# Strassen-Winograd input projection (fourth right-hand combination) and the per-head query/key operands of the mLSTM stage

A Trainium2 kernel in Tile, reviewed for correctness before it was run.

## The reference

~~~python
import jax, jax.numpy as jnp
from jax import lax
import numpy as np
D_MODEL = 1024
BATCH = 1
SEQ = 1024
DEPTH = 1
N_MEM = 256
D_MIX = D_MODEL
ML_HEADS = 4
ML_DH = D_MIX // 2 // ML_HEADS
ML_W = ML_HEADS * ML_DH
ML_CHUNK = 64
CONV_W = 4
FX_HEADS = 8
FX_DH = (D_MIX - ML_W) // FX_HEADS
FX_W = FX_HEADS * FX_DH
Q_BLOCK = 128
X_HEADS = 4
X_DH = D_MODEL // X_HEADS
D_FF = 4 * D_MODEL
EPS = 1e-6
IN_SIZES = (2 * ML_W, ML_W, ML_W, ML_HEADS, ML_HEADS, FX_W, FX_W, FX_W, FX_HEADS)
IN_COLS = 4 * ML_W + 2 * ML_HEADS + 3 * FX_W + FX_HEADS
kernel_name = "hymba_mlstm_fox_hybrid"
def rmsnorm(x, g):
    xf = x.astype(jnp.float32)
    y = xf * lax.rsqrt(jnp.mean(xf * xf, axis=-1, keepdims=True) + EPS)
    return (y * g.astype(jnp.float32)).astype(x.dtype)
def causal_conv(u, w, b):
    S = u.shape[1]
    up = jnp.pad(u, ((0, 0), (CONV_W - 1, 0), (0, 0)))
    out = b
    for j in range(CONV_W):
        out = out + up[:, j:j + S] * w[j]
    return out
def mlstm_chunkwise(q, k, v, ig, lf):
    B, S, H, dh = q.shape
    nc = S // ML_CHUNK
    k = k * (dh ** -0.5)
    def to_chunks(t):
        t = t.reshape((B, nc, ML_CHUNK) + t.shape[2:])
        return jnp.moveaxis(t, (1, 3), (0, 2))
    causal = jnp.tril(jnp.ones((ML_CHUNK, ML_CHUNK), dtype=bool))
    def body(carry, xs):
        C, n, m = carry
        qc, kc, vc, ic, fc = xs
        b = jnp.cumsum(fc, axis=-1)
        g = b[..., -1]
        dmat = b[..., :, None] - b[..., None, :] + ic[..., None, :]
        dmat = jnp.where(causal, dmat, -jnp.inf)
        m_inter = b + m[..., None]
        m_t = jnp.maximum(m_inter, jnp.max(dmat, axis=-1))
        scores = jnp.einsum('bhtd,bhsd->bhts', qc, kc) * jnp.exp(dmat - m_t[..., None])
        inter = jnp.exp(m_inter - m_t)
        num = (jnp.einsum('bhts,bhsd->bhtd', scores, vc)
               + inter[..., None] * jnp.einsum('bhed,bhtd->bhte', C, qc))
        den = scores.sum(-1) + inter * jnp.einsum('bhd,bhtd->bht', n, qc)
        h = num / jnp.maximum(jnp.abs(den), jnp.exp(-m_t))[..., None]
        a = g[..., None] - b + ic
        m_new = jnp.maximum(g + m, jnp.max(a, axis=-1))
        decay = jnp.exp(g + m - m_new)
        wa = jnp.exp(a - m_new[..., None])
        C_new = decay[..., None, None] * C + jnp.einsum('bhs,bhse,bhsd->bhed', wa, vc, kc)
        n_new = decay[..., None] * n + jnp.einsum('bhs,bhsd->bhd', wa, kc)
        return (C_new, n_new, m_new), h
    init = (jnp.zeros((B, H, dh, dh), jnp.float32), jnp.zeros((B, H, dh), jnp.float32),
            jnp.zeros((B, H), jnp.float32))
    _, hs = lax.scan(body, init, (to_chunks(q), to_chunks(k), to_chunks(v), to_chunks(ig), to_chunks(lf)))
    hs = jnp.moveaxis(hs, (0, 2), (1, 3))
    return hs.reshape(B, S, H, dh)
def forgetting_attention(q, k, v, lf):
    B, S, H, dh = q.shape
    nb = S // Q_BLOCK
    cT = jnp.cumsum(lf, axis=1).transpose(0, 2, 1)
    qb = q.reshape(B, nb, Q_BLOCK, H, dh).transpose(1, 0, 2, 3, 4)
    cb = cT.reshape(B, H, nb, Q_BLOCK).transpose(2, 0, 1, 3)
    kpos = jnp.arange(S)
    scale = dh ** -0.5
    def block(args):
        qi, ci, blk = args
        qpos = blk * Q_BLOCK + jnp.arange(Q_BLOCK)
        s = jnp.einsum('bqhd,bkhd->bhqk', qi, k, preferred_element_type=jnp.float32) * scale
        s = s + (ci[..., :, None] - cT[..., None, :])
        s = jnp.where(qpos[:, None] >= kpos[None, :], s, -jnp.inf)
        p = jax.nn.softmax(s, axis=-1)
        return jnp.einsum('bhqk,bkhd->bqhd', p.astype(v.dtype), v)
    out = lax.map(block, (qb, cb, jnp.arange(nb)))
    return out.transpose(1, 0, 2, 3, 4).reshape(B, S, H, dh)
def cross_attention(h, memn, w_q, w_kv, w_o):
    B, S, D = h.shape
    M = memn.shape[1]
    q = (h @ w_q).reshape(B, S, X_HEADS, X_DH)
    k, v = jnp.split(memn @ w_kv, 2, axis=-1)
    k = k.reshape(B, M, X_HEADS, X_DH)
    v = v.reshape(B, M, X_HEADS, X_DH)
    s = jnp.einsum('bqhd,bmhd->bhqm', q, k, preferred_element_type=jnp.float32) * (X_DH ** -0.5)
    p = jax.nn.softmax(s, axis=-1)
    o = jnp.einsum('bhqm,bmhd->bqhd', p.astype(v.dtype), v).reshape(B, S, D)
    return o @ w_o
def setup_inputs(seed: int = 0) -> dict:
    key = jax.random.key(seed)
    ks = jax.random.split(key, 24)
    f32 = jnp.float32
    def w(k, shape, fan_in):
        return jax.random.normal(k, shape, f32) * (fan_in ** -0.5)
    def gain(k, shape):
        return 1.0 + 0.1 * jax.random.normal(k, shape, f32)
    def small(k, shape):
        return 0.01 * jax.random.normal(k, shape, f32)
    return {
        "x": jax.random.normal(ks[0], (BATCH, SEQ, D_MODEL), f32),
        "mem": jax.random.normal(ks[1], (BATCH, N_MEM, D_MODEL), f32),
        "ln1": gain(ks[2], (DEPTH, D_MODEL)),
        "w_in": w(ks[3], (DEPTH, D_MODEL, IN_COLS), D_MODEL),
        "ml_conv_w": w(ks[4], (DEPTH, CONV_W, 2 * ML_W), CONV_W),
        "ml_conv_b": small(ks[5], (DEPTH, 2 * ML_W)),
        "ml_b_i": small(ks[6], (DEPTH, ML_HEADS)),
        "ml_b_f": 3.0 + 0.1 * jax.random.normal(ks[7], (DEPTH, ML_HEADS), f32),
        "ml_norm": gain(ks[8], (DEPTH, ML_W)),
        "fx_b_f": 3.0 + 0.1 * jax.random.normal(ks[9], (DEPTH, FX_HEADS), f32),
        "w_out": w(ks[10], (DEPTH, D_MIX, D_MODEL), D_MIX),
        "ln_x": gain(ks[11], (DEPTH, D_MODEL)),
        "ln_mem": gain(ks[12], (DEPTH, D_MODEL)),
        "w_xq": w(ks[13], (DEPTH, D_MODEL, D_MODEL), D_MODEL),
        "w_xkv": w(ks[14], (DEPTH, D_MODEL, 2 * D_MODEL), D_MODEL),
        "w_xo": w(ks[15], (DEPTH, D_MODEL, D_MODEL), D_MODEL),
        "ln2": gain(ks[16], (DEPTH, D_MODEL)),
        "w_ff1": w(ks[17], (DEPTH, D_MODEL, D_FF), D_MODEL),
        "w_ff2": w(ks[18], (DEPTH, D_FF, D_MODEL), D_FF),
        "ln_f": gain(ks[19], (D_MODEL,)),
    }
def reference(x, mem, ln1, w_in, ml_conv_w, ml_conv_b, ml_b_i, ml_b_f, ml_norm, fx_b_f, w_out,
              ln_x, ln_mem, w_xq, w_xkv, w_xo, ln2, w_ff1, w_ff2, ln_f):
    B, S, _ = x.shape
    splits = [int(v) for v in np.cumsum(IN_SIZES)[:-1]]
    for l in range(DEPTH):
        h = rmsnorm(x, ln1[l])
        z = h @ w_in[l]
        ml_qk, ml_v, ml_o, ml_i, ml_f, fx_q, fx_k, fx_v, fx_f = jnp.split(z, splits, axis=-1)
        ml_qk = jax.nn.silu(causal_conv(ml_qk, ml_conv_w[l], ml_conv_b[l]))
        mq, mk = jnp.split(ml_qk.astype(jnp.float32), 2, axis=-1)
        mq = mq.reshape(B, S, ML_HEADS, ML_DH)
        mk = mk.reshape(B, S, ML_HEADS, ML_DH)
        mv = ml_v.astype(jnp.float32).reshape(B, S, ML_HEADS, ML_DH)
        ig = ml_i.astype(jnp.float32) + ml_b_i[l].astype(jnp.float32)
        lf = jax.nn.log_sigmoid(ml_f.astype(jnp.float32) + ml_b_f[l].astype(jnp.float32))
        mh = mlstm_chunkwise(mq, mk, mv, ig, lf)
        mh = mh * lax.rsqrt(jnp.mean(mh * mh, axis=-1, keepdims=True) + EPS)
        mh = mh * ml_norm[l].astype(jnp.float32).reshape(ML_HEADS, ML_DH)
        ml_out = (mh.reshape(B, S, ML_W) * jax.nn.sigmoid(ml_o.astype(jnp.float32))).astype(x.dtype)
        fq = fx_q.reshape(B, S, FX_HEADS, FX_DH)
        fk = fx_k.reshape(B, S, FX_HEADS, FX_DH)
        fv = fx_v.reshape(B, S, FX_HEADS, FX_DH)
        flf = jax.nn.log_sigmoid(fx_f.astype(jnp.float32) + fx_b_f[l].astype(jnp.float32))
        fx_out = forgetting_attention(fq, fk, fv, flf).reshape(B, S, FX_W)
        x = x + jnp.concatenate([ml_out, fx_out], axis=-1) @ w_out[l]
        x = x + cross_attention(rmsnorm(x, ln_x[l]), rmsnorm(mem, ln_mem[l]), w_xq[l], w_xkv[l], w_xo[l])
        u = jax.nn.relu(rmsnorm(x, ln2[l]) @ w_ff1[l])
        x = x + (u * u) @ w_ff2[l]
    return rmsnorm(x, ln_f)
_drawn_inputs = setup_inputs
def setup_inputs(seed=0):
    import zlib
    import numpy as np
    out = dict(_drawn_inputs(seed))
    spreads = {}
    factors = {'ml_conv_b': 8.0,
     'ml_b_i': 64.0,
     'ml_b_f': 30.192,
     'fx_b_f': 31.696,
     'ln_x': 5.23,
     'ln_mem': 3.704}
    for name, (base, spread) in spreads.items():
        noise = np.random.default_rng([zlib.crc32(name.encode()), seed]).standard_normal(out[name].shape)
        drawn = base * np.exp(spread * noise) if base else spread * noise
        out[name] = __import__('jax').numpy.asarray(drawn.astype(out[name].dtype))
    for name, factor in factors.items():
        out[name] = (out[name] * factor).astype(out[name].dtype)
    return out
~~~

## The kernel before

This version gave wrong values:

~~~text
output 0 (1, 1024, 1024): relative error 9.132e-01 (under 2e-2 is asked for); farthest at (0, 772, 89): -2.6608455181121826 for 3.094611883163452
~~~

Parts that the change does not touch are left out, as marked.

~~~python
from contextlib import ExitStack, contextmanager
import numpy as np
import concourse.bass as bass
import concourse.tile as tile
from concourse import mybir
from concourse._compat import with_exitstack
F32 = mybir.dt.float32
F32R = mybir.dt.float32r
AF = mybir.ActivationFunctionType
ALU = mybir.AluOpType
PSUM = bass.MemoryType.PSUM
DRAM = bass.MemoryType.DRAM
COMPUTE = (mybir.EngineType.PE, mybir.EngineType.Activation, mybir.EngineType.DVE, mybir.EngineType.Pool)
P = 128
T = 1024
TH = 512
D = 1024
KT = D // P
NM = 256
MLH = 4
FXH = 8
FXD = 64
XH = 4
DFF = 4096
KX = 1
CA, CB = {0: (2, 2), 1: (1, 2), 2: (1, 4)}[KX]
EPS = 1e-6
BIG = 1e30
# ... lines 29 to 35 left out
def hybrid_layer(ctx: ExitStack, tc: tile.TileContext, a: dict, out: bass.AP):
    nc = tc.nc
    v, s, g = nc.vector, nc.scalar, nc.gpsimd
    pool = ctx.enter_context(tc.tile_pool(name="sb", bufs=1))
    psum = ctx.enter_context(tc.tile_pool(name="ps", bufs=1, space=PSUM))
    dram = ctx.enter_context(tc.tile_pool(name="dr", bufs=1, space=DRAM))
# ... lines 42 to 45 left out
    def sb(tag, shape, bufs, dt=F32):
        return pool.tile(shape, dt, tag=tag, name=name(tag), bufs=bufs)
# ... lines 48 to 52 left out
    BUFS = dict(a=1, b=2, c=2, d=2, e=2, f=2, p=2, y=1)
# ... lines 54 to 62 left out
    PBUFS = dict(sc=3, mm=1, m2=1, tp=2, ov=1)
    def ps_tile(tag):
        return psum.tile([P, 512], F32, tag=tag, name=name(tag), bufs=PBUFS[tag])
# ... lines 66 to 77 left out
    def const(n, shape, dt=F32):
        return pool.tile(shape, dt, tag=n, name=n, bufs=1)
# ... lines 80 to 95 left out
    def split(hi, lo, src, scale=None):
# ... lines 97 to 99 left out
        else:
            s.activation(hi, src, AF.Copy, scale=scale)
            return v.scalar_tensor_tensor(out=lo, in0=src, scalar=scale, in1=hi.bitcast(F32), op0=ALU.mult, op1=ALU.subtract)
    def sub(out_, x, y, by=v):
        by.tensor_tensor(out=out_, in0=x, in1=y, op=ALU.subtract)
    spare = {}
    last_of = {}
    @contextmanager
    def in_order(engines=COMPUTE):
# ... lines 109 to 112 left out
        for i in traced[start:]:
            if i.engine not in engines:
                continue
            if i.engine in last_of:
                tc.add_manual_dep(
# ... lines 118 to 184 left out
    rowd = dram.tile([4, T], F32, name="rowd")
# ... lines 186 to 201 left out
    VEC = {}
# ... lines 203 to 207 left out
    kxd = dram.tile([XH, P, 2, 2, NM], F32, name="kxd")
    vxd = dram.tile([XH, P, 2, 2, NM], F32, name="vxd")
    hmd = dram.tile([P, 2, KT, NM], F32, name="hmd")
    rcol_m = const("rcol_m", [P, 2])
    def mem_prepare():
        acc = w2("b")
        for i in range(KT // 2):
# ... lines 215 to 223 left out
            for x in nc.cur_bb.bb.instructions[traced:]:
                if i > 1 and x.engine == mybir.EngineType.Activation:
                    tc.add_manual_dep(
# ... lines 227 to 238 left out
    mvd = dram.tile([MLH, P, 8, 2 * P], F32, name="mvd")
# ... lines 240 to 259 left out
    GC = 16
    WV = 256 + GC
# ... lines 262 to 283 left out
    GW = 12
# ... lines 285 to 350 left out
    rows = dram.tile([MLH, T], F32, name="rows")
    gcol = const("gcol", [P, 8, MLH])
    emc = const("emc", [P, 8, MLH])
    rels = dram.tile([MLH, TH], F32, name="rels")
    decay = dram.tile([2, 2, GW, T], F32, name="decay")
# ... lines 356 to 370 left out
        v.tensor_tensor_scan(out=run[0:MLH], data0=rel[0:MLH], data1=rel[0:MLH], initial=0.0, op0=ALU.max, op1=ALU.max)
        top = steps
        v.tensor_tensor(out=top[0:MLH], in0=cum[0:MLH], in1=run[0:MLH], op=ALU.add)
        neg = on
        v.tensor_scalar(out=neg[0:MLH], in0=run[0:MLH], scalar1=-1.0, scalar2=None, op0=ALU.mult)
        load(rows, neg[0:MLH])
        load(rels, rel[0:MLH, :TH])
    def gate_cols():
        for dst, src in ((gcol, rel), (emc, steps)):
            tps = ov_()
            for j in range(8):
                nc.tensor.transpose(tps[:, j * MLH : (j + 1) * MLH], src[0:MLH, j * P : (j + 1) * P], ident[:MLH, :MLH])
            s.activation(dst.rearrange("p a b -> p (a b)"), tps[:, : 8 * MLH], AF.Copy if dst is gcol else AF.Exp, scale=1.0 if dst is gcol else -1.0)
        cut = (w4(dt=F32R)[:GW], w4(dt=F32R)[:GW])
        for sign in range(2):
            split(cut[0], cut[1], cum, 1.0 - 2.0 * sign)
            for p_ in range(2):
                load(decay[sign, p_], cut[p_].bitcast(F32))
    def token_units(w_src, sink, c):
        ws = [both(weights(w_src[c, i]), lambda t: t.rearrange("p (k c) -> p k c", k=4)) for i in range(2)]
        for t in range(8):
            hf, tt = divmod(t, 4)
            ps = mm()[:, 0:256]
            for k in range(KT):
                x = both(h[hf], lambda z: z[:, k, tt * P : (tt + 1) * P])
                mm3(ps, x, both(ws[k // 4], lambda z: z[:, k % 4]), k == 0, k == KT - 1)
            sink(t, c, ps)
            yield
    kqd = dram.tile([MLH, 2, 2, P, T], F32, name="kqd")
    ogd = dram.tile([MLH, P, T], F32, name="ogd")
    def conv_silu(z, which, hd):
        n = MLH * which + hd
        y = w4()
        cw = VEC["conv_w"] + 4 * n
        s.activation(y, z[:, 0:T], AF.Identity, scale=vec[:, cw : cw + 1], bias=vec[:, VEC["conv_b"] + n : VEC["conv_b"] + n + 1])
        for j in range(1, 4):
            v.scalar_tensor_tensor(out=y, in0=z[:, j : j + T], scalar=vec[:, cw + j : cw + j + 1], in1=y, op0=ALU.mult, op1=ALU.add)
        t = z[:, 0:T]
        s.activation(t, y, AF.Tanh, scale=0.5)
        v.scalar_tensor_tensor(out=y, in0=t, scalar=1.0, in1=y, op0=ALU.add, op1=ALU.mult)
        split(t.bitcast(F32R), y.bitcast(F32R), y, 0.5)
        load(kqd[hd, which, 0], t)
        load(kqd[hd, which, 1], y)
    def weigh(hd):
        cols = col("m", 8, 1)
        yw = w2("b")
        load(cols[:, 0:1], rows[hd : hd + 1, TH - 1 : TH].broadcast_to([P, 1]))
        load(yw, rels[hd : hd + 1].broadcast_to([P, TH]))
        s.activation(yw, yw, AF.Exp, bias=cols[:, 0:1])
        return cols, yw
    def whole(parts, hf):
        t = w2("p")
        c = slice(hf * TH, hf * TH + TH)
        g.tensor_tensor(out=t, in0=parts[0][:, c].bitcast(F32), in1=parts[1][:, c].bitcast(F32), op=ALU.add)
        return t
    def carried(hd, y, values, cols, yw):
        m0, m1, n_ = (cols[:, i : i + 1] for i in range(3))
        v.tensor_tensor_reduce(out=yw, in0=y, in1=yw, scale=float(P) ** -0.5, scalar=0.0, op0=ALU.mult, op1=ALU.add, accum_out=n_)
        kt = mm()
        for j in range(4):
            nc.tensor.transpose(kt[:, j * P : (j + 1) * P], yw[:, j * P : (j + 1) * P], ident)
        kh, kl = w2("d", dt=F32R), w2("e", dt=F32R)
        split(kh, kl, kt)
        ps = mm()
        for j in range(4):
            for t in (kl, kh):
                nc.tensor.matmul(ps[:, 0:256], t[:, j * P : (j + 1) * P], values(j), start=j == 0 and t is kl, stop=j == 3 and t is kh)
        c32 = w2("c", P)
        s.activation(c32, ps[:, P : 2 * P], AF.Copy)
        v.tensor_tensor(out=c32, in0=ps[:, 0:P], in1=c32, op=ALU.add)
        c2 = w2("p", 2 * P, F32R)
        hi, lo = c2[:, 0:P], c2[:, P:]
        v.tensor_scalar(out=m1, in0=m0, scalar1=-1.0, scalar2=None, op0=ALU.mult)
        split(hi, lo, c32)
        return m1, (hi, lo), n_
    def carry(hd, q, y, m1, c, n_):
        e = w2("c")
        load(e, rows[hd : hd + 1, TH:].broadcast_to([P, TH]))
        s.activation(e, e, AF.Exp, bias=m1)
        ps = mm()
        mm3(ps, c, both(q, lambda t: t[:, TH:]), True, True)
        num, den = w2("f"), w2("b")
        v.tensor_tensor(out=num, in0=ps, in1=e, op=ALU.mult)
        v.scalar_tensor_tensor(out=den, in0=y, scalar=n_, in1=e, op0=ALU.mult, op1=ALU.mult)
        return num, den
    mix = dram.tile([2, 2, P, KT, TH], F32, name="mix")
    facd = dram.tile([MLH, T], F32, name="facd")
    def ml_head(hd, q, k, values, og, num1, den1):
        fac = col("fac", 8)
        nums = []
        dens = col("dens", 8)
        sqs = col("sqs", 8)
        for hf in range(2):
            nmb = w2("a")
            load(nmb, rows[hd : hd + 1, hf * TH : hf * TH + TH].broadcast_to([P, TH]))
            num = ov_()
            acc = den1 if hf else w2("b")
            last = 4 * hf + 3
            for j in range(4 * hf, last + 1):
                d0 = j - 4 * hf
                c0 = min(d0 * P, 256)
                sp = sc()
                ks = both(k, lambda z: z[:, j * P : (j + 1) * P])
                mm3(sp[:, c0:], ks, both(q, lambda z: z[:, hf * TH + c0 : hf * TH + TH]), True, True)
                wt = acc if j == 0 else w2("c")
                s.activation(wt[:, c0:], nmb[:, c0:], AF.Exp, bias=gcol[:, j, hd : hd + 1])
                n_ = d0 * P + P - c0
                g.affine_select(out=wt[:, c0 : c0 + n_], in_=wt[:, c0 : c0 + n_], pattern=[[1, n_]], compare_op=ALU.is_ge, fill=0.0, base=c0 - d0 * P, channel_multiplier=-1)
                v.scalar_tensor_tensor(out=wt[:, c0:], in0=sp[:, c0:], scalar=float(P) ** -0.5, in1=wt[:, c0:], op0=ALU.mult, op1=ALU.mult)
                wh, wl = w2("d", dt=F32R), w2("e", dt=F32R)
                split(wh[:, c0:], wl[:, c0:], wt[:, c0:])
                if j:
                    g.tensor_tensor(out=acc[:, c0:], in0=wt[:, c0:], in1=acc[:, c0:], op=ALU.add)
                vj = values(j)
                mm3(num[:, c0:], (vj[:, :P], vj[:, P:]), (wh[:, c0:], wl[:, c0:]), d0 == 0, j == last)
            sq = w2("c")
            if hf:
                nsb = num1
                v.tensor_tensor(out=nsb, in0=num, in1=nsb, op=ALU.add)
                s.activation(sq, nsb, AF.Square)
            else:
                nsb = w2("f")
                s.activation(nsb, num, AF.Copy)
                s.activation(sq, num, AF.Square)
            ps = sc()
            sum_cols(ps[:, 0:4], acc, 4)
            sum_cols(ps[:, 4:8], sq, 4)
            s.activation(dens[:, 4 * hf : 4 * hf + 4], ps[:, 0:4], AF.Abs)
            v.tensor_copy(sqs[:, 4 * hf : 4 * hf + 4], ps[:, 4:8])
            nums.append(nsb)
        v.tensor_tensor(out=dens, in0=dens, in1=emc[:, :, hd], op=ALU.max)
        rd = col("rd", 8)
        v.reciprocal(rd, dens)
        v.tensor_tensor(out=sqs, in0=sqs, in1=rd, op=ALU.mult)
        v.tensor_tensor(out=sqs, in0=sqs, in1=rd, op=ALU.mult)
        rsqrt_cols(fac, sqs, 1.0 / P, 8)
        v.tensor_tensor(out=fac, in0=fac, in1=rd, op=ALU.mult)
        yield
        for hf in range(2):
            fb = w2("a")
            at = facd[hd : hd + 1]
            if hf == 0:
                to_row(fb, fac, 8, at, sc)
            else:
                load(fb, at[:, TH:].broadcast_to([P, TH]))
            yield
            y = nums[hf]
            v.scalar_tensor_tensor(out=y, in0=y, scalar=vec[:, VEC["ml_norm"] + hd : VEC["ml_norm"] + hd + 1], in1=fb, op0=ALU.mult, op1=ALU.mult)
            v.scalar_tensor_tensor(out=y, in0=og[:, hf * TH : hf * TH + TH], scalar=1.0, in1=y, op0=ALU.add, op1=ALU.mult)
            yh, yl = w2("y", dt=F32R), y.bitcast(F32R)
            split(yh, yl, y, 0.5)
            load(mix[hf, 0, :, hd], yh.bitcast(F32))
            load(mix[hf, 1, :, hd], yl.bitcast(F32))
    fqk = dram.tile([2, 2, 4, P, T], F32, name="fqk")
    fvd = dram.tile([FXH, P, 8, 2 * FXD], F32, name="fvd")
    def fv_sink(t, c, ps):
        o = rotate("b", "p", "c").bitcast(F32R).rearrange("p (h e c) -> p h e c", h=4, e=2)
        split(o[:, :, 0], o[:, :, 1], ps.rearrange("p (h c) -> p h c", h=4), rcol[:, t : t + 1])
        load(fvd[4 * c : 4 * c + 4, :, t].rearrange("h p c -> p h c"), o.bitcast(F32).rearrange("p h e c -> p h (e c)"))
    closing = iter(())
    banks[:] = ["tp", "m2", "tp", "sc", "mm", "sc", "sc"]
    turn[0] = 0
    for t, _ in enumerate(token_units(a["w_mv"], mv_sink, 1)):
        if t == 1:
            row_first()
        if t == 3:
            gate_rows()
    gate_cols()
    with tc.issue_after(last_sum.ins):
        mem_prepare()
    I_RIGHT = {}
    for c, hf, k0 in (("11", 0, 0), ("21", 0, 4), ("22", 1, 4)):
        I_RIGHT[c] = [both(h[hf], lambda t: t[:, k0 + k]) for k in range(4)]
    for c in ("t1", "t2", "t3"):
        t = act()
        I_RIGHT[c] = [(t[:, k], t[:, 4 + k]) for k in range(4)]
    I_RIGHT["t4"] = [(t[:, :TH], t[:, TH:]) for t in (w4(dt=F32R) for _ in range(4))]
    def in_right(k):
        x = {}
        for c, tag, hf, n in (("11", "d", 0, k), ("12", "e", 1, k), ("22", "f", 1, 4 + k), ("21", "p", 0, 4 + k)):
            x[c] = w2(tag)
            load(x[c], a["x"][:, n, hf * TH : hf * TH + TH])
            s.activation(x[c], x[c], AF.Copy, scale=vec[:, VEC["ln1"] + n :][:, 0:1])
        y = x["11"]
        sub(y, x["12"], y)
        split(*I_RIGHT["t1"][k], y)
        sub(y, x["22"], y, g)
        split(*I_RIGHT["t2"][k], y)
        sub(x["12"], x["22"], x["12"], g)
        split(*I_RIGHT["t3"][k], x["12"])
        sub(y, y, x["21"], g)
        split(*I_RIGHT["t4"][k], y)
    for k in range(4):
        in_right(k)
    I_NAMES = {1: "11", 2: "21", 5: "t1", 6: "t2", 3: "22", 7: "t3", 4: "t4"}
    i_cycle = ("sc", "mm", "tp", "sc", "m2", "tp", "sc", "ov")
    def i_bank():
        turn[0] += 1
        return ps_tile(i_cycle[turn[0] % 8])
    in_pairs = [("o", 0), ("o", 1)]
    for hd in range(MLH):
        in_pairs += [("kq", hd), ("fx", hd)]
    IP = len(in_pairs)
    def in_tiles(kind, i):
        return {"kq": (MLH + i, i), "fx": (12 + i, 16 + i), "o": (8 + 2 * i, 9 + 2 * i)}[kind]
    in_both = lambda p_: [(q_, i) for i in I_NAMES for q_ in (p_, p_ + 1)]
    in_jobs = in_both(0)
    for p_ in range(2, IP):
        in_jobs += [(p_, 1)] + ([(p_ - 1, 4)] if p_ > 2 else []) + [(p_, i) for i in (5, 2, 6, 3, 7)]
    in_jobs.append((IP - 1, 4))
    I_GROUP = {1: 0, 2: 0, 5: 1, 6: 1, 7: 2, 3: 2}
    in_first = {}
    for at, (p_, i) in enumerate(in_jobs):
        if i in I_GROUP:
            in_first.setdefault((p_, I_GROUP[i]), at)
    in_prep = sorted(in_first, key=in_first.get)
    in_raws, in_cuts = {}, {}
    def left_in(p_, group):
        if group == 0:
            in_raws[p_] = [sb("wr", [P, 1024], 2) if p_ != 1 else z4()[:, :1024] for _ in range(2)]
            for raw, n in zip(in_raws[p_], reversed(in_tiles(*in_pairs[p_]))):
                load(raw, a["w_in"][n])
        r2, r1 = in_raws[p_]
        x11, x12, x21, x22 = r1[:, :TH], r1[:, TH:], r2[:, :TH], r2[:, TH:]
        if group == 0:
            h22, l22 = (w2(t, dt=F32R) for t in "bc")
            split(h22, l22, x22)
            in_cuts[p_, 4] = both((h22, l22), lambda t: t.rearrange("p (k c) -> p k c", k=4))
        hi, lo = (sb(t, [P, 1024], 3, F32R) for t in ("wh", "wl"))
        split(hi, lo, (r1, r2, r1)[group])
        if group == 0:
            by = g if p_ > 1 else v
            by.tensor_tensor(out=x21, in0=x21, in1=x22, op=ALU.add)
            sub(x22, x21, x11, by)
            sub(x12, x12, x22, by)
            sub(x11, h22.bitcast(F32), x22, by)
            by.tensor_tensor(out=x11, in0=x11, in1=l22.bitcast(F32), op=ALU.add)
        for e in range(2):
            in_cuts[p_, ((1, 2), (5, 6), (7, 3))[group][e]] = both((hi, lo), lambda t: t[:, e * TH : e * TH + TH].rearrange("p (k c) -> p k c", k=4))
    class InPair:
        def __init__(self, kind, i):
            self.kind, self.i = kind, i
            self.u = {}
            if kind == "kq":
                self.z = [z4(), z4()]
                for z in self.z:
                    g.memset(z[:, 0:3], 0.0)
        def room(self, c, *tags):
            if self.kind == "kq":
                hf = int(c[1]) - 1
                self.u[c] = self.z[int(c[0]) - 1][:, 3 + hf * TH : 3 + hf * TH + TH]
            else:
                self.u[c] = rotate(*tags)
            return self.u[c]
        def row_of(self, c):
            hf = int(c[1]) - 1
            return row[:, hf * TH : hf * TH + TH]
        def add(self, out_, ps, x):
            v.tensor_tensor(out=out_, in0=ps, in1=x, op=ALU.add)
        def run(self, i, l):
            r = I_RIGHT[I_NAMES[i]]
            at_ = {1: "a", 2: "a", 5: "c", 3: "c", 6: "b", 7: "b", 4: "b"}[i]
            if i in (1, 5, 6):
                setattr(self, at_, i_bank())
            ps = getattr(self, at_)
            for k in range(4):
                mm3(ps, both(l, lambda t: t[:, k]), r[k], i in (1, 5, 6) and k == 0, k == 3, True)
            u = self.u
            if i == 1:
                self.p1 = w2("p") if self.kind != "o" else firsts[:, TH * self.i :][:, :TH]
                s.activation(self.p1, ps, AF.Copy)
            elif i == 2:
                v.tensor_tensor(out=self.room("11", "a", "y"), in0=ps, in1=self.row_of("11"), op=ALU.mult)
                self.done("11")
            elif i == 5:
                self.add(self.room("22", "e"), ps, self.p1)
            elif i in (6, 3):
                if "12" not in u:
                    self.add(self.room("12", "f"), ps, self.p1)
                else:
                    self.add(u["12"], ps, u["12"])
                    self.scale("12")
            elif i == 7:
                self.add(u["22"], ps, u["22"])
                self.scale("22")
            elif i == 4:
                if self.kind != "kq":
                    u["21"] = self.p1
                self.add(u["21"] if "21" in u else self.room("21"), ps, self.p1)
                self.scale("21")
        def scale(self, c):
            g.tensor_tensor(out=self.u[c], in0=self.u[c], in1=self.row_of(c), op=ALU.mult)
            self.done(c)
        def done(self, c):
            n, hf = int(c[0]) - 1, int(c[1]) - 1
            x, at_ = self.u[c], slice(hf * TH, hf * TH + TH)
            if self.kind == "o":
                s.activation(x, x, AF.Tanh, scale=0.5)
                load(ogd[2 * self.i + n, :, at_], x)
            elif self.kind == "fx":
                hi, lo = w2("d", dt=F32R), x.bitcast(F32R)
                split(hi, lo, x, None if n else FXD ** -0.5)
                load(fqk[n, 0, self.i, :, at_], hi.bitcast(F32))
                load(fqk[n, 1, self.i, :, at_], x)
            elif c in ("12", "21"):
                conv_silu(self.z[n], 1 - n, self.i)
    firsts = w4()
    in_open = {}
    for at, (p_, i) in enumerate(in_jobs):
        while in_prep and in_first[in_prep[0]] <= at + 5:
            left_in(*in_prep.pop(0))
        pair = in_open.setdefault(p_, None) or InPair(*in_pairs[p_])
        in_open[p_] = pair
        pair.run(i, in_cuts.pop((p_, i)))
        if i == 4:
            del in_open[p_]
    closing = iter(())
    def ml_loads(hd):
        qk = quarters(F32R)
        for t, src in zip(qk, (kqd[hd, 1, 0], kqd[hd, 1, 1], kqd[hd, 0, 0], kqd[hd, 0, 1])):
            load(t.bitcast(F32), src)
        mv = [w4((P, 4, 256), F32R) for _ in range(2)]
        for i, t in enumerate(mv):
            load(t.bitcast(F32), mvd[hd, :, 4 * i : 4 * i + 4])
        og = w4()
        load(og, ogd[hd])
        return qk[:2], qk[2:], lambda j: mv[j // 4][:, j % 4], og
    banks[:] = ["mm", "tp", "m2", "tp"]
    fv_steps = [t for c in range(2) for t in [token_units(a["w_fv"], fv_sink, c)]]
    def fv_next(n):
        while n and fv_steps:
            try:
                next(fv_steps[0])
                n -= 1
            except StopIteration:
                fv_steps.pop(0)
    for hd in range(MLH):
        q, k, values, og = ml_loads(hd)
        weighed = weigh(hd)
        state = carried(hd, whole(k, 0), values, *weighed)
        sums = carry(hd, q, whole(q, 1), *state)
        next(closing, None)
        fv_next(1)
        next(closing, None)
        fv_next(1)
        closing_now = ml_head(hd, q, k, values, og, *sums)
        next(closing, None)
        closing = closing_now
        next(closing)
        fv_next(2)
    fv_next(16)
    row_m = row[:, :NM]
    to_row(row_m, rcol_m, 2, rowd[1:2, :NM])
    stacks = []
    for _ in range(2):
        t = act().rearrange("p a b -> p (a b)").rearrange("p (i c) -> p i c", i=4)
        for at_, i in ((0, 3), (96, 2)):
            g.memset(t[at_ : at_ + 32, 2:4].bitcast(F32), 0.0)
            g.memset(t[at_ : at_ + 2, i].bitcast(F32), 1.0)
        stacks.append(t)
    coming = []
    def fx_load(hd):
        n, e = divmod(hd, 2)
        hs = stacks[hd % 2]
        rng = slice(e * FXD, e * FXD + FXD)
        even, odd, mid = slice(0, P, 2), slice(1, P, 2), slice(32, 32 + FXD)
        for rows_, i, which, part in ((even, 0, 0, 0), (odd, 0, 0, 1), (even, 1, 1, 0), (odd, 1, 1, 0), (mid, 2, 0, 0), (mid, 3, 1, 1)):
            coming.append((hs[rows_, i], fqk[which, part, n, rng, :]))
        for at_, i, sign in ((0, 2, 0), (96, 3, 1)):
            coming.append((hs[at_ : at_ + 2, i], decay[sign, :, MLH + hd, :]))
    def fx_step():
        if coming:
            dst, src = coming.pop(0)
            load(dst.bitcast(F32), src)
    class Tile:
        def __init__(self, hd, i, pt):
            self.hd, self.i, self.pt = hd, i, pt
            self.wid = (i + 1) * P
            self.parts = [(c0, min(c0 + TH, self.wid)) for c0 in range(0, self.wid, TH)]
            self.mxs, self.dens = col("mx", 2), col("den", 2)
            self.ps = []
        def score(self, e):
            qs, kh, qs2, kl = (stacks[self.hd % 2][:, i] for i in range(4))
            it = slice(self.i * P, self.wid)
            c0, c1 = self.parts[e]
            c2 = max(c1, c0 + 256)
            sp = sc()
            nc.tensor.matmul(sp[:, : c2 - c0], qs2[:, it], kl[:, c0:c2], start=True, stop=False)
            nc.tensor.matmul(sp[:, : c2 - c0], qs[:, it], kh[:, c0:c2], start=False, stop=True)
            self.ps.append(sp[:, : c1 - c0])
        def top(self, e):
            ps = self.ps[e]
            if e + 1 < len(self.parts):
                v.tensor_reduce(out=self.mxs[:, e : e + 1], in_=ps, axis=mybir.AxisListType.X, op=ALU.max, negate=True)
            else:
                v.tensor_tensor_reduce(
                    out=ps,
                    in0=ps,
                    in1=causal[:, TH - ps.shape[1] :],
                    scale=-1.0,
                    scalar=self.mxs[:, 0:1] if e else BIG,
                    op0=ALU.add,
                    op1=ALU.min,
                    accum_out=self.mxs[:, e : e + 1],
                )
        def exp(self, e):
            s.activation(self.pt[:, slice(*self.parts[e])], self.ps[e], AF.Exp, bias=self.mxs[:, e : e + 1], scale=1.0 if e + 1 < len(self.parts) else -1.0, accum_out=self.dens[:, e : e + 1])
            if e:
                s.activation(self.mxs[:, 0:1], self.mxs[:, 0:1], AF.Exp, bias=self.mxs[:, 1:2], scale=-1.0)
        def scale(self):
            den = self.dens[:, 0:1]
            if len(self.parts) > 1:
                v.scalar_tensor_tensor(out=den, in0=den, scalar=self.mxs[:, 0:1], in1=self.dens[:, 1:2], op0=ALU.mult, op1=ALU.add)
            v.reciprocal(den, den)
            for e, c in enumerate(self.parts):
                x = self.pt[:, slice(*c)]
                g.tensor_scalar(out=x, in0=x, scalar1=den, scalar2=self.mxs[:, 0:1] if e + 1 < len(self.parts) else 1.0, op0=ALU.mult, op1=ALU.mult)
    cut_turn = [0]
    class Values:
        def __init__(self, hd, hf, j, pts, fv, ov):
            self.hd, self.hf, self.j, self.pts, self.fv, self.ov = hd, hf, j, pts, fv, ov
            self.d0 = max(0, j - 4 * hf)
            self.last = j == 4 * hf + 3
        def turn(self):
            self.ps = tp()
            for d in range(self.d0, 4):
                nc.tensor.transpose(self.ps[:, d * P : (d + 1) * P], self.pts[d][:, self.j * P : (self.j + 1) * P], ident)
        def cut(self):
            c = slice(self.d0 * P, TH)
            cut_turn[0] += 1
            if cut_turn[0] % 3:
                self.p = w2("d", dt=F32R), w2("e", dt=F32R)
            else:
                t = w4(dt=F32R)
                self.p = t[:, :TH], t[:, TH:]
            ph, pl = self.p
            if self.d0 == 3:
                for t in self.p:
                    g.memset(t[:, 256:384].bitcast(F32), 0.0)
            split(ph[:, c], pl[:, c], self.ps[:, c])
        def add(self):
            c0 = min(self.d0 * P, 256)
            for t in self.p[::-1]:
                nc.tensor.matmul(self.ov[:, c0:], self.fv[:, self.j], t[:, c0:], start=self.j == 0 and t is self.p[1], stop=self.last and t is self.p[0])
    om = {}
    def fx_close(hd, hf, ov):
        if hd % 2 == 0:
            om[hf] = w2("f")
        rng = slice(hd % 2 * FXD, hd % 2 * FXD + FXD)
        t = w2("c")
        s.activation(t[0:FXD], ov[FXD:], AF.Copy)
        v.tensor_tensor(out=om[hf][rng], in0=ov[0:FXD], in1=t[0:FXD], op=ALU.add)
    def fx_store(hd, hf):
        if hd == FXH - 1:
            t = w4(dt=F32R)
            mix_fx[hf].append((t[:, :TH], t[:, TH:]))
            split(*mix_fx[hf][-1], om[hf])
            return
        hi, lo = w2("y", dt=F32R), om[hf].bitcast(F32R)
        split(hi, lo, om[hf])
        def store():
            load(mix[hf, 0, :, MLH + hd // 2], hi.bitcast(F32))
            load(mix[hf, 1, :, MLH + hd // 2], lo.bitcast(F32))
        late.append(store)
    rooms = {}
    def score_parts():
        for hd in range(FXH):
            for hf in range(2):
                if hf:
                    t = act(F32).rearrange("p a b -> p (a b)").rearrange("p (i c) -> p i c", i=4)
                    rooms[hd, hf] = [t[:, d, : (5 + d) * P] for d in range(4)]
                else:
                    t = [w4((P, 2, TH)) for _ in range(2)]
                    rooms[hd, hf] = [t[d // 2][:, d % 2, : (1 + d) * P] for d in range(4)]
                for d in range(4):
                    x = Tile(hd, 4 * hf + d, rooms[hd, hf][d])
                    for e in range(len(x.parts)):
                        yield x, e
            if hd + 2 < FXH:
                fx_load(hd + 2)
    def fv_load(hd):
        t = w4((P, 8, P), F32R)
        load(t.bitcast(F32), fvd[hd])
        return t
    def value_steps():
        fvs = {0: fv_load(0)}
        for hd in range(FXH):
            if hd == FXH - 1:
                mix_fx_in()
            for hf in range(2):
                ov = ov_()
                for j in range(4 * hf + 4):
                    yield Values(hd, hf, j, rooms[hd, hf], fvs[hd], ov)
                del rooms[hd, hf]
                if hf == 0 and hd + 1 < FXH:
                    fvs[hd + 1] = fv_load(hd + 1)
            del fvs[hd]
    x1d = dram.tile([2, P, KT, TH], F32, name="x1d")
    late = []
    ROOM = ("p", "b", "p", "b", "a")
    def void(_):
        return None
    def key_unit(n):
        def run(ws):
            w = both(ws[0], lambda t: t.rearrange("p (k c) -> p k c", k=KT))
            ps = mm()
            for k in range(KT):
                mm3(ps[:, :NM], both(w, lambda t: t[:, k]), (hm[:, 0, k], hm[:, 1, k]), k == 0, k == KT - 1)
                yield 1.8, k == KT - 1, lambda: sink(ps)
        def sink(ps):
            t = rotate(*ROOM).rearrange("p (e c) -> p e c", e=2)
            v.tensor_tensor(out=t[:, 1], in0=ps[:, :NM], in1=row_m, op=ALU.mult)
            def store():
                split(t[:, 0].bitcast(F32R), t[:, 1].bitcast(F32R), t[:, 1])
                return lambda: void(load(kxd[n // 2, :, :, n % 2], t))
            return store
        return [a["w_xk"][n]], run
# ... lines 888 to 992 left out
    LAG, LEAD_, AGE = 2, 13, 3
# ... lines 994 to 1070 left out
    RATE, DELAY = 3.5, 3
# ... lines 1072 to 1118 left out
    X_ORDER = (1, 2, 5, 6, 3, 7, 4)
    X_RIGHT = {1: "11", 2: "21", 5: "t1", 6: "t2", 3: "22", 7: "t3", 4: "t4"}
    X_GROUP = {1: 0, 2: 0, 5: 1, 6: 1, 3: 2, 7: 2}
    R = {}
# ... lines 1123 to 1130 left out
    def right_side(k):
# ... lines 1132 to 1143 left out
        cut_right("22", k, y2)
        sub(x1, x2, x1, g)
        cut_right("t1", k, x1)
        sub(x1, y2, x1, g)
        cut_right("t2", k, x1)
        sub(x2, y2, x2, g)
        cut_right("t3", k, x2)
        sub(fourth[0][:, k], y1, x1, g)
    def q_room(kk):
        return [rotate(*tags).bitcast(F32R) for tags in ((("b",), ("c",)), (("p",), ("a", "y")))[kk]]
# ... lines 1154 to 1168 left out
    def left_query(hd, group):
# ... lines 1170 to 1179 left out
        if group == 0:
            x_cuts[hd, 4] = both((h22, l22), lambda t: t.rearrange("p (k c) -> p k c", k=4))
            v.tensor_tensor(out=x21, in0=x21, in1=x22, op=ALU.add)
            sub(x22, x21, x11, g)
            sub(x12, x12, x22, g)
            sub(x11, h22.bitcast(F32), x22, g)
            g.tensor_tensor(out=x11, in0=x11, in1=l22.bitcast(F32), op=ALU.add)
        for e in range(2):
# ... lines 1188 to 1224 left out
    X_LEAD = 5
# ... lines 1226 to 1260 left out
    x2d = dram.tile([P, KT // 2, 2, 2, TH], F32, name="x2d")
# ... lines 1262 to 1271 left out
    NB = 8
    ORDER = ("11", "t1", "t3", "t2", "21", "t4", "22")
    right = [dram.tile([7, P, 2, 2, TH], F32, name=f"right{b}") for b in range(NB - 1)]
    plain = dram.tile([4, P, 2, 2, TH], F32, name="plain")
# ... lines 1276 to 1282 left out
    H = {}
# ... lines 1284 to 1292 left out
    def left_up(p_, group):
# ... lines 1294 to 1299 left out
        if group == 0:
# ... lines 1301 to 1304 left out
            by.tensor_tensor(out=x21, in0=x21, in1=x22, op=ALU.add)
            sub(x22, x21, x11, by)
            sub(x12, x12, x22, by)
            sub(x11, h22.bitcast(F32), x22, by)
            by.tensor_tensor(out=x11, in0=x11, in1=l22.bitcast(F32), op=ALU.add)
        for e in range(2):
# ... lines 1311 to 1314 left out
    RIGHTS = {1: "11", 2: "21", 5: "t1", 6: "t2", 3: "22", 7: "t3", 4: "t4"}
    NP = len(todo)
# ... lines 1317 to 1321 left out
    GROUP = {1: 0, 2: 0, 5: 1, 6: 1, 7: 2, 3: 2}
# ... lines 1323 to 1327 left out
    LEAD = 5
# ... lines 1329 to 1402 left out
    for n in range(KT):
# ... lines 1404 to 1410 left out
        k = n % 4
        sub(ys[0][k], ys[1][n], ys[0][k])
        cut_h("t2" if n > 3 else "t1", 0, (k,))
    H.update({c: h_tile() for c in ("22", "t3", "t4")})
    parts = [[ys[hf][4 * i + k] for k in range(4)] for i in range(2) for hf in range(2)]
    def third(k):
        y12, y22 = parts[1][k], parts[3][k]
        sub(y12, y22, y12)
        cut_h("t3", 1, (k,))
    def fourth(k):
        y11, y21 = parts[0][k], parts[2][k]
        sub(y21, y21, y11)
        cut_h("t4", 0, (k,))
    rest = [lambda k=k: cut_h("22", 1, (k,)) for k in range(4)] + [lambda k=k: third(k) for k in range(4)] + [lambda k=k: fourth(k) for k in range(4)]
# ... lines 1425 to 1471 left out
    def put_right(b, k, pair):
# ... lines 1473 to 1476 left out
        def one():
            sub(t1, u12, u11)
            put(to("11"), u11)
        def two():
            x = w4()
            t[2], t[4] = x[:, :TH], x[:, TH:]
            sub(t[2], u22, t1)
            sub(u12, u22, u12, g)
            put(to("t1"), t1)
        def four():
            sub(t[4], t[2], u21)
            put(to("22"), u22)
        return [one, two, lambda: put(to("t3"), u12), four, lambda: put(to("21"), u21), lambda: put(to("t2"), t[2]), lambda: put(to("t4"), t[4])]
# ... lines 1490 to 1530 left out
    SEVEN = (1, 5, 7, 6, 2, 4, 3)
# ... lines 1532 to 1543 left out
    def residual(m, at):
# ... lines 1545 to 1551 left out
        elif at < 3:
            sub(t, t, kept[m], g)
        y = x2[m // 2][:, m % 2, i, hf]
        v.tensor_tensor(out=y, in0=y, in1=t, op=ALU.add)
# ... lines 1556 to 1697 left out
def kernel(**inputs):
# ... lines 1699 to 1702 left out
    aps = {n: nc.dram_tensor(n, x.shape, mybir.dt.from_np(x.dtype), kind="ExternalInput").ap() for n, x in arrays.items()}
    out = nc.dram_tensor("out", [P, KT, T], F32, kind="ExternalOutput").ap()
# ... lines 1705 to 1710 left out
~~~

## The change

The input projection multiplies 2x2 blocks with seven products in the Winograd form. Products 6, 7 and 4 accumulate in one PSUM bank, so the fourth right-hand operand is formed as B21 - T2 and product 4 can simply be added. The mLSTM head loader fetches the key halves first, because the carried state needs them first, and returns the pairs in the order `q, k` that its caller unpacks. Together the two edits should bring the output back to the reference.

~~~diff
--- before.py
+++ after.py
@@ -557,9 +557,9 @@
         sub(y, x["22"], y, g)
         split(*I_RIGHT["t2"][k], y)
         sub(x["12"], x["22"], x["12"], g)
         split(*I_RIGHT["t3"][k], x["12"])
-        sub(y, y, x["21"], g)
+        sub(y, x["21"], y, g)
         split(*I_RIGHT["t4"][k], y)
     for k in range(4):
         in_right(k)
     I_NAMES = {1: "11", 2: "21", 5: "t1", 6: "t2", 3: "22", 7: "t3", 4: "t4"}
@@ -693,9 +693,9 @@
         for i, t in enumerate(mv):
             load(t.bitcast(F32), mvd[hd, :, 4 * i : 4 * i + 4])
         og = w4()
         load(og, ogd[hd])
-        return qk[:2], qk[2:], lambda j: mv[j // 4][:, j % 4], og
+        return qk[2:], qk[:2], lambda j: mv[j // 4][:, j % 4], og
     banks[:] = ["mm", "tp", "m2", "tp"]
     fv_steps = [t for c in range(2) for t in [token_units(a["w_fv"], fv_sink, c)]]
     def fv_next(n):
         while n and fv_steps:
~~~

## The check

The check is the build for the chip, then a run in the instruction-level simulator with its race detector on. The run must end, and the outputs must be finite and agree with the reference within bounds. The ways it can end:

A. it passes
B. a data race: two accesses to the same memory (SBUF, PSUM or DRAM) that nothing orders, a PSUM bank conflict among them
C. a semaphore race: a wait that different increments can meet, or an increment or clear that is not ordered with a wait and can change what the wait sees
D. deadlock or hang: instructions wait on each other for ever, whether the build finds the cycle, the simulator stops, or the run times out
E. NaN or inf turns up in an output or on the way
F. wrong values: finite, but they differ from the reference by more than the check allows
G. a read of memory that was never written or still holds another tile's data, or an access out of bounds
H. the build refuses the kernel: no space, an operand or instruction that the hardware rules do not allow, or a check of the builder such as low-precision accumulation
I. the chip stops the program with an error

## The review, before the run

**Sign of the fourth operand.** `sub(out_, x, y)` computes x - y.
- In `in_right`, y becomes B12 - B11 (T1), then B22 - T1 (T2). `x["12"]` becomes B22 - B12 (T3).
- On the left, `left_in` gives x21 = A21 + A22 (S1), x22 = S1 - A11 (S2) and x12 = A12 - S2 (S4). It gives x11 = A22 - S2 = A11 - A21 (S3).
- `(r1, r2, r1)[group]` maps these to products (1,2), (5,6) and (7,3). Product 4 uses the saved cut of A22.

`InPair.run` starts banks only for 1, 5 and 6, so bank "b" holds P6, then P6+P7, then P6+P7+P4.
- Block 21 is `add(..., ps, self.p1)` = P1+P6+P7+P4. Winograd's block is P1+P6+P7-A22(T2-B21), so the operand must be B21 - T2.
- `sub(y, x["21"], y, g)` gives that; the old line had the opposite sign.
- Block 12 is (P6+P1)+(P5+P3), block 22 is (P5+P1)+(P6+P7), and block 11 is P1+P2. All three are right.
- The later stages agree: `sub(fourth[0][:, k], y1, x1, g)` and `sub(y21, y21, y11)`.

**In-place hazard.** The output aliases in1 instead of in0 on GpSimd. `sub(y, x["22"], y, g)` already does this elementwise on equal patterns. The tiles, engine and instruction order are unchanged.

**Query and key identity.**
- `in_tiles` gives "kq" as `(MLH + i, i)`. `reversed` with `r2, r1` makes r1 tile MLH+i, so z[0] is tile MLH+i and z[1] is tile i.
- `conv_silu(self.z[n], 1 - n, self.i)` stores z[0] as which=1 and z[1] as which=0. The convolution vector index `MLH * which + hd` follows the same tile numbers.
- In reference column order, which=0 is the query. `ml_loads` loads which=1 first, so `qk[2:]` is the query and `qk[:2]` the key.
- The caller's `q, k, values, og` now matches. Each pair stays (hi, lo).

**Use of q and k.**
- `carried(hd, whole(k, 0), ...)` weights keys by exp(rel - run at 511). `carry` multiplies q[:, TH:] by exp(run at 511 - run_t).
- `ml_head` uses key blocks as stationary and queries as moving, and its mask base `c0 - d0 * P` is for keys on partitions. At d0=3, c0=256 and base=-128, so column 256+x is kept when 256+x >= 384+p. Correct.
- The denominator sums masked scores plus q times n and is floored by exp(-top). This matches the reference with its initial m of 0.

**Buffers.** The four loads of `quarters` keep their targets and order, so slots get their first writes in the same sequence. Both pairs were already read through the end of the head. "p" has two slots: whole(k), c2 and whole(q) fit, since whole(k) is last read by the multiply-reduce. No new DRAM region or dependency appears.

**PSUM.** Starts and stops are untouched. Each bank's first product clears the written bits before the rest accumulate, as the Trainium skill's "PSUM — Partial Sum Buffer" page requires.

**Forgetting attention.** Hi/lo rows interleave correctly, decay rows pair with ones, and the negated maximum feeds both exponentials consistently.

**Numerics.** All values but the `causal` mask are float32 or hi/lo splits. The earlier finite output gives no reason to expect NaN.

**Least trusted place.** The down projection is largely omitted. `put_right` uses T2 - B21, the opposite sign. A subtraction of product 4 would make it consistent, but that step is not shown. Host packing of `w_in` and `conv_w` is also hidden. The prior error of 0.913 could contain a third cause there, although the two corrected faults alone explain an error of that size.

Chances: A 0.80, B 0.02, C 0.01, D 0.01, E 0.01, F 0.12, G 0.01, H 0.01, I 0.01.

Forecast: A

## The result

The version passed the check. It also gave the right result on a Trainium2 chip.

## Why

The version before ran to the end with finite values and a relative error of 9.132e-01. The version after passes. The diff has two edits, and both concern which numbers reach which operand.

**Sign of the fourth right operand.**
- In `in_right`, `y` becomes T2 = B22 - B12 + B11.
- On the left, `left_in` gives products 6 and 7 the factors A21 + A22 - A11 and A11 - A21, and product 4 the saved cut of A22.
- In `run`, `if i in (1, 5, 6):` takes a new bank, so products 7 and 4 add into the bank of product 6.
- At `i == 4` the kernel computes that bank plus `self.p1`, so block 21 = P1 + P6 + P7 + A22·T4.
- The algebra needs A22·B21 - A22·T2, so T4 must be B21 - T2. `sub(y, x["21"], y, g)` gives exactly this.
- The old `sub(y, y, x["21"], g)` left block 21 wrong by 2·A22·(T2 - B21), which is finite and raises no error.

Block 21 covers tokens 0 to 511 of the second tile in each pair. For "fx" that tile holds the keys, because only `n == 0` gets the scale `FXD ** -0.5`. Wrong early keys reach every later query through the attention. An error at token 772, in the second half, is therefore compatible with this fault.

**Query and key.**
- `reversed(in_tiles(...))` makes `r1` tile MLH + i, so `z[0]` comes from it.
- `conv_silu(self.z[n], 1 - n, self.i)` files `z[0]` under which = 1.
- In the reference the query columns come first, so which = 0 is the query if the host packs tiles in column order. The passing run supports that.
- `ml_loads` fetches `kqd[hd, 1, 0], kqd[hd, 1, 1]` first, so `qk[:2]` is the key.
- `return qk[2:], qk[:2], ...` now matches `q, k, values, og = ml_loads(hd)`.

With the old order, `whole(k, 0)` built the carried state from queries, and the scores were k_t·q_s in place of q_t·k_s. Shapes and dtypes agree either way, so nothing in the build could notice.

**In-place write.** The new line has its output equal to `in1`. `sub(y, x["22"], y, g)` has the same form on the same engine, and each element depends only on its own position. The preceding `split(*I_RIGHT["t2"][k], y)` reads `y` before the overwrite. That read and the write are accesses to one tile, which the framework orders by semaphore.

**Accumulation.** `i in (1, 5, 6) and k == 0` still marks the first matmul in each bank. The Trainium skill's "PSUM — Partial Sum Buffer" page says that such a matmul clears the written bits of its bank and later ones add. A start flag on product 7 or 4 would have dropped the earlier partial sum.

**Slots.** The four loads in `ml_loads` keep their targets and order, and only the readers are exchanged. In "p" (two slots), `whole(k, 0)` is last read by the multiply-reduce before `c2` is written. `whole(q, 1)` can then take its place.

**What is not settled.** Each edit alone was not run, so the share of each in the 0.913 is unknown. The algebra for the sign, and the index trace with the passing run for the pair order, show that each old line was wrong, not how much it cost. The pass limits any remaining error to the allowed bound, and does not prove the omitted parts exact.

## On a chip

The Trainium skill's "ScalarE: Activation LUTs" page gives measured errors for the chip's activation tables, such as up to 165 ULP for exp. This kernel uses Exp and Tanh in several of the stages shown. The run on a Trainium2 chip gave the right result, so these errors did not spoil it for this input; nothing shown says how the simulator models the tables.

## The review in hindsight

The forecast was right. Two steps decided it. One was expanding the bank of product 6 to "P6, then P6+P7, then P6+P7+P4" and comparing that with Winograd's block 21. The other was following `reversed`, `1 - n` and the load order until "`qk[2:]` is the query and `qk[:2]` the key".

Two sentences claim more than was shown. "The two corrected faults alone explain an error of that size" was not computed; the algebra gives the form of each error, not its size, and neither edit was run alone. "No new DRAM region or dependency appears" is loose. The regions are the same, but the swap exchanges which loads `whole(k, 0)` and the score matmuls wait for. What keeps this safe is that the framework derives those waits from the tiles actually read, and that the order of loads and slots did not change.

Leaving 0.12 on wrong values for a possible third cause in the omitted down projection or the hidden host packing was reasonable, and the pass shows there was none beyond the bound.

## What to carry to other kernels

In a Winograd-style product that accumulates several terms in one bank, write out the sum each bank holds at each read, and derive the sign of every operand from whether the term is added or subtracted. A wrong sign there need not raise any error or leave the finite range, so compare against a reference as well. When a loader returns pairs of equal shape, follow each from its storage index to the name the caller unpacks, since neither shape nor dtype tells query from key. If two faults are fixed together, a pass does not say how much either one cost.
